# A change to a kernel

A Trainium2 kernel in raw Bass. Each change is traced through the code before it is run; then its result is given, and at the end why.

## The inputs

From the reference program:

~~~python
D_MODEL = 2048
BATCH = 1
SEQ = 256
DEPTH = 1
N_MIXERS = 3
CHUNK = 128
A_WIDTH = D_MODEL
A_HEADS = 8
A_HEAD_DIM = A_WIDTH // A_HEADS
B_WIDTH = D_MODEL
B_GROUPS = 4
B_GROUP_DIM = B_WIDTH // B_GROUPS
POOL_WINDOWS = (2, 4, 8, 16)
C_WIDTH = D_MODEL
CONV_WIDTH = 31
N_EXPERTS = 16
N_GROUPS = 4
EXPERTS_PER_GROUP = N_EXPERTS // N_GROUPS
TOP_K = 2
D_EXPERT = D_MODEL // 2
EXPERT_BLOCK = 128
RMS_EPS = 1e-6
LN_EPS = 1e-5
kernel_name = 'hybrid_gmlp_pool_conformer_grouped_moe'
_drawn_inputs = setup_inputs
def setup_inputs(seed: int = 0) -> dict:
    key = jax.random.key(seed)
    ks = iter(jax.random.split(key, 32))
    nrm = lambda shape, scale: jax.random.normal(next(ks), shape, jnp.float32) * scale
    na, nb, nc = (len(range(m, DEPTH, N_MIXERS)) for m in range(N_MIXERS))
    out_scale = (2.0 * DEPTH) ** -0.5
    return {
        'x': nrm((BATCH, SEQ, D_MODEL), 1.0),
        'norm_mix_g': 1.0 + nrm((DEPTH, D_MODEL), 0.05),
        'norm_ffn_g': 1.0 + nrm((DEPTH, D_MODEL), 0.05),
        'final_g': 1.0 + nrm((D_MODEL,), 0.05),
        'a_w_in': nrm((na, D_MODEL, 2 * A_WIDTH), D_MODEL ** -0.5),
        'a_v_gain': 1.0 + nrm((na, A_WIDTH), 0.05),
        'a_w_s': nrm((na, A_HEADS, CHUNK, CHUNK), 0.5 * CHUNK ** -0.5),
        'a_b_s': 1.0 + nrm((na, A_HEADS, CHUNK), 0.1),
        'a_w_out': nrm((na, A_WIDTH, D_MODEL), A_WIDTH ** -0.5 * out_scale),
        'b_w_in': nrm((nb, D_MODEL, B_WIDTH), D_MODEL ** -0.5),
        'b_w_grp': nrm((nb, B_GROUPS, B_GROUP_DIM, B_GROUP_DIM), B_GROUP_DIM ** -0.5),
        'b_b_grp': nrm((nb, B_GROUPS, B_GROUP_DIM), 0.02),
        'b_scale': 1.0 + nrm((nb, B_WIDTH), 0.1),
        'b_w_out': nrm((nb, B_WIDTH, D_MODEL), B_WIDTH ** -0.5 * out_scale),
        'c_w_in': nrm((nc, D_MODEL, 2 * C_WIDTH), D_MODEL ** -0.5),
        'c_dw_w': nrm((nc, CONV_WIDTH, C_WIDTH), CONV_WIDTH ** -0.5),
        'c_dw_b': nrm((nc, C_WIDTH), 0.02),
        'c_ln_g': 1.0 + nrm((nc, C_WIDTH), 0.05),
        'c_ln_b': nrm((nc, C_WIDTH), 0.02),
        'c_w_out': nrm((nc, C_WIDTH, D_MODEL), C_WIDTH ** -0.5 * out_scale),
        'router_w': nrm((D_MODEL, N_EXPERTS), D_MODEL ** -0.5),
        'router_b': nrm((N_EXPERTS,), 0.01),
        'moe_w_gate': nrm((DEPTH, N_EXPERTS, D_MODEL, D_EXPERT), D_MODEL ** -0.5),
        'moe_w_up': nrm((DEPTH, N_EXPERTS, D_MODEL, D_EXPERT), D_MODEL ** -0.5),
        'moe_w_down': nrm((DEPTH, N_EXPERTS, D_EXPERT, D_MODEL), D_EXPERT ** -0.5 * out_scale),
    }
def setup_inputs(seed=0):
    import zlib
    import numpy as np
    out = dict(_drawn_inputs(seed))
    spreads = {}
    factors = {}
    for name, (base, spread) in spreads.items():
        noise = np.random.default_rng([zlib.crc32(name.encode()), seed]).standard_normal(out[name].shape)
        drawn = base * np.exp(spread * noise) if base else spread * noise
        out[name] = __import__('jax').numpy.asarray(drawn.astype(out[name].dtype))
    for name, factor in factors.items():
        out[name] = (out[name] * factor).astype(out[name].dtype)
    return out
~~~

## The kernel

This version passes the check below. Parts that the changes do not touch are left out, as marked.

~~~python
import concourse.bass as bass
from concourse import mybir
from contextlib import ExitStack
def hybrid_trunk_kernel(nc, x_in, norm_mix_g, norm_ffn_g, final_g, a_w_in, a_v_gain, a_w_s, a_b_s,
                        a_w_out, router_w, router_b, w_gate, w_up, w_down, out):
    f32, f32r, bf16, i32 = mybir.dt.float32, mybir.dt.float32r, mybir.dt.bfloat16, mybir.dt.int32
    ALU = mybir.AluOpType
    ACT = mybir.ActivationFunctionType
    AX = mybir.AxisListType
    P = 128
    SEQ, D = x_in.shape[1], x_in.shape[2]
    NB = SEQ // P
    KD = D // P
    HEADS, CHUNK = a_w_s.shape[1], a_w_s.shape[2]
    HD = D // HEADS
    E, F = w_gate.shape[1], w_gate.shape[3]
    GROUPS = 4
    PER_GROUP = E // GROUPS
    TOK = 64
    BANK = 512
    PIECE = 1024
    SLOTS = 10
    ITEM_DOUBLES = 12
    PLAIN = 14
    HALF = 2048
    PIECE_UNITS = KD // 2
    PIECES_IN, PIECES_OUT = 2 * D // PIECE, D // PIECE
    PIECES = PIECES_IN + PIECES_OUT
    V_PARTS = (SEQ // P) * (D // BANK)
    GU = 8
    MORE = 8
    MAX_ITEMS = E + MORE
    RMS_EPS = 1e-6
    BIG = 1e30
    TINY = 1.2e-38
    QUAD = 32
    SET_OF = [0, 1, 0, 1, 1, 0]
    FAR = 1024.0
    with ExitStack() as ctx:
        def sb(name, shape, dt=f32, at=ctx):
            return at.enter_context(nc.sbuf_tensor(name, shape, dt))
        def sem(name):
            return ctx.enter_context(nc.semaphore(name))
# ... lines 44 to 70 left out
        before = sb("before", [P, P], bf16, at=tables)
# ... lines 72 to 74 left out
        q_idx = sb("q_idx", [P, MORE, 1], at=tables)
        fold = sb("fold", [P, E], at=tables)
        tok_i = sb("tok_i", [P, 2 * TOK], i32, at=tables)
        e_idx = sb("e_idx", [P, 1, E], at=tables)
        e_i = sb("e_i", [P, E], i32, at=tables)
        later_i = sb("later_i", [P, PER_GROUP, PER_GROUP], i32, at=tables)
        wins_from = sb("wins_from", [P, 1, PER_GROUP, PER_GROUP], at=tables)
        expd = sb("expd", [P, NB, E], at=tables)
        sel = sb("sel", [P, NB * GROUPS, PER_GROUP], at=tables)
        red = sb("red", [P, NB, 8], at=tables)
        diff = sb("diff", [P, NB * GROUPS, PER_GROUP, PER_GROUP], at=tables)
        beaten = sb("beaten", [P, NB * GROUPS, PER_GROUP], at=tables)
        top_sel = sb("top_sel", [P, NB * GROUPS, PER_GROUP], at=tables)
        gscore = sb("gscore", [P, NB, GROUPS], at=tables)
        gdiff = sb("gdiff", [P, NB, GROUPS, GROUPS], at=tables)
        gbeaten = sb("gbeaten", [P, NB * GROUPS, 1], at=tables)
        gpick = sb("gpick", [P, NB * GROUPS, 1], at=tables)
        assigned = sb("assigned", [P, NB, E], bf16, at=tables)
        wsel = sb("wsel", [P, NB, E], at=tables)
        extra = sb("extra", [P, 1, E], at=tables)
        upto = sb("upto", [P, 1, E], at=tables)
        start = sb("start", [P, 1, E], at=tables)
        ids_f = sb("ids_f", [P, MAX_ITEMS], at=tables)
        tables.close()
        sil = sb("sil", [P, BANK])
        hid = sil
        hid_t = sil[:, :].rearrange("p (f t) -> p f t", f=4)
        place = sb("place", [P, NB, 2 * TOK])
        back = sb("back", [P, SEQ])
        xg_b = sb("xg_b", [P, KD // 2, TOK])
        def xg(k):
            return xg_a[:, k, :] if k < KD // 2 else xg_b[:, k - KD // 2, :]
        blocks = sb("blocks", [P, 8, 2 * HALF])
        v = blocks[:, 5, :].rearrange("p (n d) -> p n d", n=NB)
        u = blocks[:, 6, :].rearrange("p (n d) -> p n d", n=NB)
        z = blocks[:, 5:7, :].rearrange("p h (n d) -> p h n d", n=NB)
        h2_t = blocks[:, 6, :].rearrange("p (k n) -> p k n", k=KD)
        gain_bc = blocks[:, 7, 0:D]
        ws_t = blocks[:, 7, D:D + HEADS * CHUNK].rearrange("p (h s) -> p h s", h=HEADS)
        scratch = blocks[:, 6, :]
        ws_raw = scratch[:, 0:HEADS * CHUNK].rearrange("p (h s) -> p h s", h=HEADS)
        xg_t = scratch[:, 1024:2048].rearrange("p (b k n) -> p b k n", b=2, k=2)
        vec_raw = scratch[0:KD + HEADS, 2048:2176]
        def raw_unit(j):
            return blocks[:, j // 2, j % 2 * HALF:(j % 2 + 1) * HALF]
        mix = ExitStack()
        act_hi = sb("act_hi", [P, KD, SEQ], f32r, at=mix)
        act_lo = sb("act_lo", [P, KD, SEQ], f32r, at=mix)
        w_hi = sb("w_hi", [P, 2, PIECE], f32r, at=mix)
        w_lo = sb("w_lo", [P, 2, PIECE], f32r, at=mix)
        mix.close()
        acc = sb("acc", [P, NB, D])
        late = sb("late", [P, 2, 2 * HALF])
        bank = [ctx.enter_context(nc.psum_tensor(f"bank{b}", [P, BANK], f32)) for b in range(8)]
        x_loaded = [sem(f"x_loaded{b}") for b in range(4)]
        first_x_loaded = sem("first_x_loaded")
        first_slab_loaded = sem("first_slab_loaded")
        vecs_loaded = sem("vecs_loaded")
        ws_loaded = sem("ws_loaded")
        router_loaded = sem("router_loaded")
        gain_loaded = sem("gain_loaded")
        unit_loaded = [sem(f"unit_loaded{j}") for j in range(PIECE_UNITS)]
        double_loaded = [sem(f"double_loaded{r}") for r in range(SLOTS)]
        loaded_again = [sem(f"loaded_again{r}") for r in range(2)]
        ident_ready = sem("ident_ready")
        ws_masked = sem("ws_masked")
        vecs_transposed = sem("vecs_transposed")
        vecs_ready = sem("vecs_ready")
        x_transposed = sem("x_transposed")
        x_scaled = sem("x_scaled")
        act_hi_ready = sem("act_hi_ready")
        act_ready = sem("act_ready")
        ws_transposed = sem("ws_transposed")
        ws_ready = sem("ws_ready")
        hi_split = sem("hi_split")
        tile_split = sem("tile_split")
        tile_used = sem("tile_used")
        half_done = sem("half_done")
        sq_done = sem("sq_done")
        sq_v_done = sem("sq_v_done")
        roots_done = sem("roots_done")
        norm_chain = sem("norm_chain")
        rinv_ready = sem("rinv_ready")
        z_ready = sem("z_ready")
        v_ready = sem("v_ready")
        mixed = sem("mixed")
        gated = sem("gated")
        gated_t = sem("gated_t")
        h2_ready = sem("h2_ready")
        h2_transposed = sem("h2_transposed")
        h2_t_ready = sem("h2_t_ready")
        consts_ready = sem("consts_ready")
        pool_step = sem("pool_step")
        rwg_ready = sem("rwg_ready")
        logits_done = sem("logits_done")
        quarters_done = sem("quarters_done")
        quarter_ready = sem("quarter_ready")
        shift_ready = sem("shift_ready")
        exp_done = sem("exp_done")
        assigned_ready = sem("assigned_ready")
        ranks_done = sem("ranks_done")
        count_ready = sem("count_ready")
        tables_ready = sem("tables_ready")
        row_a_ready = sem("row_a_ready")
        row_b_ready = sem("row_b_ready")
        row_transposed = sem("row_transposed")
        chain = sem("chain")
        acc_set = sem("acc_set")
        pick_ready = sem("pick_ready")
        place_ready = sem("place_ready")
        gathered = sem("gathered")
        xg_ready = sem("xg_ready")
        step_done = sem("step_done")
        sil_ready = sem("sil_ready")
        hid_ready = sem("hid_ready")
        hid_transposed = sem("hid_transposed")
        hid_t_ready = sem("hid_t_ready")
        y_ready = sem("y_ready")
        last_y_half_done = sem("last_y_half_done")
        last_y_ready = sem("last_y_ready")
        place_transposed = sem("place_transposed")
        back_ready = sem("back_ready")
        scattered = sem("scattered")
        acc_added = sem("acc_added")
        out_ready = sem("out_ready")
        stored = sem("stored")
        w_in_v = a_w_in[0].rearrange("(k p) c -> p k c", p=P)
        w_out_v = a_w_out[0].rearrange("(k p) c -> p k c", p=P)
        gate_v = w_gate[0].rearrange("e (j p s) c -> p e j (s c)", p=P, s=4)
        up_v = w_up[0].rearrange("e (j p s) c -> p e j (s c)", p=P, s=4)
        down_v = w_down[0].rearrange("e (j p s) c -> p e j (s c)", p=P, s=2)
        x_v = x_in[0].rearrange("(b p) d -> p b d", p=P)
        out_v = out[0].rearrange("(b p) d -> p b d", p=P)
        FIRST = [4, 5, 7, 0, 1, 2, 3, 8, 9, 6]
        def slot(r):
            at = FIRST[r]
            return blocks[:, at, :] if at < 8 else late[:, at - 8, :]
        LOOP_SLOT = [8, 9, 0, 1, 2, 3, 8, 9, 4, 5, 6, 7]
        LOOP_FREE = [6 - 12, 7 - 12, 4 - 12, 5 - 12, 6 - 12, 7 - 12, 0, 1, 8 - 12, 9 - 12, 10 - 12, 11 - 12]
        LAST_SLOT = [0, 1, 2, 3, 8, 9, 4, 5, 6, 7, 0, 1]
        LAST_FREE = [2 - 12, 3 - 12, 4 - 12, 5 - 12, 6 - 12, 7 - 12, 8 - 12, 9 - 12, 10 - 12, 11 - 12, 0, 1]
        BEFORE_LOOP = [len([q for q in range(PLAIN * ITEM_DOUBLES) if q % SLOTS == r]) for r in range(SLOTS)]
        def slot_of(i, unit, last=False):
            if isinstance(i, int):
                return (i * ITEM_DOUBLES + unit) % SLOTS
            return (LAST_SLOT if last else LOOP_SLOT)[unit]
        def load_of(i, unit, last=False):
            r = slot_of(i, unit, last)
            if isinstance(i, int):
                return double_loaded[r], 16 * ((i * ITEM_DOUBLES + unit) // SLOTS + 1)
            if not last and unit in (6, 7):
                return loaded_again[unit - 6], i * 16 + 16 * (1 - PLAIN)
            own = 2 if last and unit >= SLOTS else 1
            return double_loaded[r], i * 16 + 16 * (BEFORE_LOOP[r] - PLAIN + own)
        final_gain = slot(2)[:, 0:D]
        block = ctx.enter_context(nc.Block())
        @block.sync
        def _(sp):
            sp.dma_start(vec_raw[0:KD, :], norm_mix_g[0].rearrange("(k p) -> k p", p=P)).then_inc(vecs_loaded, 16)
            sp.dma_start(vec_raw[KD:KD + HEADS, :], a_b_s[0]).then_inc(vecs_loaded, 16)
            def load_x(c):
                cols = slice(c * BANK, (c + 1) * BANK)
                sp.dma_start(x[:, :, cols], x_v[:, :, cols]).then_inc(x_loaded[c], 16)
            first = 2 * P
            sp.dma_start(x[:, :, 0:first], x_v[:, :, 0:first]).then_inc(first_x_loaded, 16)
            sp.dma_start(raw_unit(0)[:, 0:PIECE], w_in_v[:, 0, D:D + PIECE]).then_inc(first_slab_loaded, 16)
            sp.dma_start(x[:, :, first:BANK], x_v[:, :, first:BANK]).then_inc(x_loaded[0], 16)
            sp.dma_start(raw_unit(0)[:, PIECE:2 * PIECE], w_in_v[:, 1, D:D + PIECE]).then_inc(unit_loaded[0], 16)
            load_x(1)
            for p in range(PIECES):
                for j in range(0 if p else 1, PIECE_UNITS):
                    if p >= 1:
                        sp.wait_ge(tile_split, KD * (p - 1) + 2 * j + 2)
                    if p < PIECES_IN:
                        c = ((p + 2) % PIECES_IN) * PIECE
                        src = w_in_v[:, 2 * j:2 * j + 2, c:c + PIECE]
                    else:
                        c = (p - PIECES_IN) * PIECE
                        src = w_out_v[:, 2 * j:2 * j + 2, c:c + PIECE]
                    sp.dma_start(raw_unit(j).rearrange("p (k c) -> p k c", k=2), src)\
                      .then_inc(unit_loaded[j], 16)
                    if p == 0 and j < 3:
                        load_x(j + 1)
                if p == 0:
                    sp.dma_start(ws_raw, a_w_s[0].rearrange("h t s -> t h s")).then_inc(ws_loaded, 16)
                if p == 1:
                    sp.dma_start(gain_bc, a_v_gain.to_broadcast([P, D])).then_inc(gain_loaded, 16)
                if p == 2:
                    sp.dma_start(rw[:, :, :].rearrange("p (m s) e -> p m (s e)", s=4),
                                 router_w.rearrange("(m p s) e -> p m (s e)", p=P, s=4)).then_inc(router_loaded, 16)
                    sp.dma_start(rb[:, 0, :], router_b.rearrange("(a e) -> a e", a=1).to_broadcast([P, E]))\
                      .then_inc(router_loaded, 16)
                    sp.dma_start(ffn_gain[:, :].rearrange("p (m s) -> p m s", s=4),
                                 norm_ffn_g[0].rearrange("(m p s) -> p m s", p=P, s=4)).then_inc(router_loaded, 16)
            def load_double(expert, unit, r, loaded):
                if unit < GU:
                    src = (gate_v, up_v)[unit % 2][:, expert, unit // 2, :]
                else:
                    src = down_v[:, expert, unit - GU, :]
                dst = slot(r)
                if not isinstance(expert, int):
                    dst = dst.unsqueeze(1)
                sp.dma_start(dst, src).then_inc(loaded, 16)
            for q in range(PLAIN * ITEM_DOUBLES):
                r = q % SLOTS
                if q >= SLOTS:
                    sp.wait_ge(step_done, q - SLOTS + 1)
                elif q == 1:
                    sp.wait_ge(mixed, HEADS)
                elif FIRST[q] < 4:
                    sp.wait_ge(tile_split, KD * (PIECES - 1) + 4 * FIRST[q] + 4)
                elif FIRST[q] == 8:
                    sp.wait_ge(tile_used, KD * PIECES)
                elif FIRST[q] == 6:
                    sp.wait_ge(quarters_done, 1)
                load_double(q // ITEM_DOUBLES, q % ITEM_DOUBLES, r, double_loaded[r])
            sp.wait_ge(tables_ready, 1)
            last_item = sp.value_load(before_last[0:1, 0:1], min_val=E - 2, max_val=MAX_ITEMS - 2) + 1
            def expert_of(i):
                return bass.ds(sp.value_load(item_expert[0:1, bass.ds(i, 1)], min_val=0, max_val=E - 1), 1)
            with sp.Fori(PLAIN, last_item) as i:
                expert = expert_of(i)
                for unit in range(ITEM_DOUBLES):
                    sp.wait_ge(step_done, i * ITEM_DOUBLES + (LOOP_FREE[unit] + 1))
                    load_double(expert, unit, slot_of(i, unit), load_of(i, unit)[0])
            expert = expert_of(last_item)
            for unit in range(ITEM_DOUBLES):
                sp.wait_ge(step_done, last_item * ITEM_DOUBLES + (LAST_FREE[unit] + 1))
                load_double(expert, unit, slot_of(last_item, unit, last=True), double_loaded[LAST_SLOT[unit]])
            sp.wait_ge(step_done, last_item * ITEM_DOUBLES + 3)
            sp.dma_start(final_gain, final_g.rearrange("(a d) -> a d", a=1).to_broadcast([P, D]))\
              .then_inc(gain_loaded, 16)
            for n in range(2 * NB):
                b, c = n // 2, n % 2 * PIECE
                sp.wait_ge(out_ready, n + 1)
                sp.dma_start(out_v[:, b, c:c + PIECE], acc[:, b, c:c + PIECE]).then_inc(stored, 16)
            sp.wait_ge(stored, 16 * 2 * NB)
        @block.gpsimd
        def _(pool):
            nc.gpsimd.memset(ident[:, :], 0.0).then_inc(pool_step, 1)
            nc.gpsimd.memset(eps[:, :], RMS_EPS).then_inc(pool_step, 1)
            pool.wait_ge(pool_step, 2)
            nc.gpsimd.affine_select(out=ident[:, :], in_=ident[:, :], compare_op=ALU.not_equal, fill=1.0,
                                    base=0, pattern=[[-1, P]], channel_multiplier=1).then_inc(ident_ready, 1)
            pool.wait_ge(ws_loaded, 16)
            nc.gpsimd.affine_select(out=ws_raw, in_=ws_raw, compare_op=ALU.is_ge, fill=0.0, base=0,
                                    pattern=[[0, HEADS], [-1, CHUNK]], channel_multiplier=1).then_inc(ws_masked, 1)
            nc.gpsimd.memset(rwg[:, :, :], 0.0).then_inc(consts_ready, 1)
            nc.gpsimd.memset(ones[:, :], 1.0).then_inc(pool_step, 1)
            nc.gpsimd.memset(ones_row[:, :], 1.0).then_inc(pool_step, 1)
            nc.gpsimd.memset(before[:, :], 1.0).then_inc(pool_step, 1)
            nc.gpsimd.iota(tok_i[:, :], pattern=[[0, 2], [1, TOK]], base=0, channel_multiplier=0).then_inc(pool_step, 1)
            nc.gpsimd.iota(e_i[:, :], pattern=[[1, E]], base=0, channel_multiplier=0).then_inc(pool_step, 1)
            nc.gpsimd.iota(later_i[:, :, :], pattern=[[-1, PER_GROUP], [1, PER_GROUP]], base=0,
                           channel_multiplier=0).then_inc(pool_step, 1)
            nc.gpsimd.iota(q_i[:, :], pattern=[[1, MORE]], base=0, channel_multiplier=0).then_inc(pool_step, 1)
            pool.wait_ge(pool_step, 9)
            nc.gpsimd.affine_select(out=before[:, :], in_=before[:, :], compare_op=ALU.is_gt, fill=0.0, base=0,
                                    pattern=[[1, P]], channel_multiplier=-1).then_inc(pool_step, 1)
            pool.wait_ge(pool_step, 10)
            nc.gpsimd.affine_select(out=before[:, :], in_=before[:, :], compare_op=ALU.not_equal, fill=FAR, base=0,
                                    pattern=[[1, P]], channel_multiplier=-1).then_inc(consts_ready, 1)
            nc.gpsimd.tensor_copy(tok_of[:, :], tok_i[:, :]).then_inc(consts_ready, 1)
            nc.gpsimd.tensor_copy(e_idx[:, 0, :], e_i[:, :]).then_inc(consts_ready, 1)
            nc.gpsimd.tensor_scalar(wins_from[:, 0, :, :], later_i[:, :, :], 0.0, -TINY, ALU.is_lt, ALU.mult)\
              .then_inc(consts_ready, 1)
            nc.gpsimd.tensor_copy(q_idx[:, :, 0], q_i[:, :]).then_inc(consts_ready, 1)
            nc.gpsimd.memset(rank_of[:, :, :], -FAR).then_inc(consts_ready, 1)
            nc.gpsimd.memset(weight_of[:, :, :], 0.0).then_inc(consts_ready, 1)
        @block.scalar
        def _(act):
            act.wait_ge(vecs_transposed, 1)
            nc.scalar.copy(vec_cols[:, :], bank[0][:, 0:KD + HEADS]).then_inc(vecs_ready, 1)
            for g in range(KD // 2):
                act.wait_ge(x_scaled, g + 1)
                nc.scalar.copy(act_hi[:, 2 * g:2 * g + 2, :], xg_t[:, g % 2, :, :]).then_inc(act_hi_ready, 1)
            act.wait_ge(first_x_loaded, 16)
            for c in range(4):
                act.wait_ge(x_loaded[c], 16)
            for b in range(NB):
                nc.scalar.activation(v[:, b, :], x[:, b, :], ACT.Square, accum_out=ss[:, b:b + 1]).then_inc(sq_done, 1)
            act.wait_ge(sq_done, NB)
            nc.scalar.activation(root[:, 0:2], ss[:, 0:2], ACT.Sqrt, bias=eps[:, 0:1], scale=1.0 / D)\
              .then_inc(roots_done, 1)
            def gelu_piece(p):
                half, c0 = p // 2, p % 2 * PIECE
                act.wait_ge(tile_used, KD * (p + 1))
                for c in range(2):
                    for b in range(NB):
                        last = nc.scalar.activation(z[:, half, b, c0 + c * BANK:c0 + (c + 1) * BANK],
                                                    bank[4 * (p % 2) + 2 * c + b][:, :], ACT.Gelu_apprx_tanh,
                                                    scale=rinv[:, b:b + 1])
                        last.then_inc(z_ready, 1)
# ... lines 368 to 382 left out
            def high_halves(heads):
                for h in heads:
                    act.wait_ge(gated_t, h + 1)
                    nc.scalar.copy(act_hi[:, 2 * h:2 * h + 2, :].rearrange("p k n -> p (k n)"), bank[h % 4][:, :])\
                      .then_inc(act_hi_ready, 1)
            high_halves(range(4))
            gelu_piece(3)
            high_halves(range(4, HEADS))
            def h2_by_features(half):
                for g in range(4 * half, 4 * half + 4):
                    act.wait_ge(h2_transposed, g + 1)
                    nc.scalar.copy(h2_t[:, 2 * g:2 * g + 2, :].rearrange("p k n -> p (k n)"), bank[4 + g % 4][:, :])\
                      .then_inc(h2_t_ready, 1)
# ... lines 396 to 416 left out
            last_item = act.value_load(before_last[0:1, 0:1], min_val=E - 2, max_val=MAX_ITEMS - 2) + 1
            def item(i, last=False):
                act.wait_ge(place_transposed, i + 1)
                nc.scalar.copy(back[:, :], bank[5][:, 0:SEQ]).then_inc(back_ready, 1)
                if not last:
                    act.wait_ge(gathered, i * 2 + 3)
                    nc.scalar.copy(x_row, bank[6][:, :]).then_inc(row_a_ready, 1)
                act.wait_ge(step_done, i * ITEM_DOUBLES + GU)
                nc.scalar.activation(sil[TOK:P, :], bank[0][0:TOK, :], ACT.Silu).then_inc(sil_ready, 1)
                nc.scalar.activation(sil[0:TOK, :], bank[1][TOK:P, :], ACT.Silu).then_inc(sil_ready, 1)
                act.wait_ge(hid_transposed, i + 1)
                nc.scalar.copy(hid_t[:, :, :].rearrange("p f t -> p (f t)"), bank[4][:, :]).then_inc(hid_t_ready, 1)
                if last:
                    act.wait_ge(last_y_half_done, 1)
                    nc.scalar.copy(y[:, 0, :], bank[2][:, :]).then_inc(y_ready, 1)
                else:
                    act.wait_ge(step_done, (i + 1) * ITEM_DOUBLES)
                    nc.scalar.copy(y[:, 0, :], bank[2][:, :])
                    nc.scalar.copy(y[:, 1, :], bank[3][:, :]).then_inc(y_ready, 1)
# ... lines 436 to 457 left out
        def _(dve):
            V = nc.vector
            links = [0]
            def link(ins):
                links[0] += 1
                ins.then_inc(chain, 1)
                dve.wait_ge(chain, links[0])
            def split_tile(piece, k, tiles_before=None):
                n = piece * KD + k
                raw = raw_unit(k // 2)[:, (k % 2) * PIECE:(k % 2 + 1) * PIECE]
                if tiles_before is not None and k < 2:
                    dve.wait_ge((first_slab_loaded, unit_loaded[0])[k], 16)
                elif k % 2 == 0:
# ... lines 471 to 478 left out
            def scale_x(g):
                dve.wait_ge(x_transposed, g + 1)
                if g >= 2:
                    dve.wait_ge(act_ready, g - 1)
                gain = vec_cols[:, 2 * g:2 * g + 2].unsqueeze(2).to_broadcast([P, 2, SEQ])
                V.tensor_tensor(xg_t[:, g % 2, :, :], bank[4 + g % 4][:, :].rearrange("p (k n) -> p k n", k=2), gain,
                                ALU.mult).then_inc(x_scaled, 1)
            def low_half_of_x(g):
                dve.wait_ge(act_hi_ready, g + 1)
                V.tensor_tensor(act_lo[:, 2 * g:2 * g + 2, :], xg_t[:, g % 2, :, :],
                                act_hi[:, 2 * g:2 * g + 2, :].bitcast(f32), ALU.subtract).then_inc(act_ready, 1)
# ... lines 490 to 503 left out
            def scale_v(part):
                b, cols = part % NB, slice(part // NB * BANK, (part // NB + 1) * BANK)
                V.scalar_tensor_tensor(out=v[:, b, cols], in0=v[:, b, cols], scalar=rinv[:, 2 + b:3 + b],
                                       in1=gain_bc[:, cols], op0=ALU.mult, op1=ALU.mult).then_inc(v_ready, 1)
            def gate_head(h):
                dve.wait_ge(mixed, h + 1)
                for b in range(NB):
                    cols = slice(h * HD, (h + 1) * HD)
                    last = V.scalar_tensor_tensor(out=u[:, b, cols], in0=bank[h % 4][:, b * HD:(b + 1) * HD],
                                                  scalar=vec_cols[:, KD + h:KD + h + 1],
                                                  in1=u[:, b, cols], op0=ALU.add, op1=ALU.mult)
                last.then_inc(gated, 1)
            def low_half(h):
                dve.wait_ge(act_hi_ready, KD // 2 + h + 1)
                V.tensor_tensor(act_lo[:, 2 * h:2 * h + 2, :].rearrange("p k n -> p (k n)"), bank[h % 4][:, :],
                                act_hi[:, 2 * h:2 * h + 2, :].rearrange("p k n -> p (k n)").bitcast(f32),
                                ALU.subtract).then_inc(act_ready, 1)
            def add_residual(piece, c, blocks=range(NB)):
                for b in blocks:
                    at = (piece - PIECES_IN) * PIECE + c * BANK
                    V.tensor_tensor(x[:, b, at:at + BANK], x[:, b, at:at + BANK],
                                    bank[4 * SET_OF[piece] + 2 * c + b][:, :], ALU.add).then_inc(h2_ready, 1)
# ... lines 526 to 622 left out
            def take_half(n, g):
                dve.wait_ge(row_transposed, 2 * n + (g + 1))
                dst = (xg_a, xg_b)[g][:, :, :].rearrange("p (h s) t -> p s h t", h=2)
                gain = ffn_gain[:, 8 * g:8 * g + 8].rearrange("p (h s) -> p s h", h=2)
                V.tensor_tensor(dst, bank[6 + g][:, :].rearrange("p (s h t) -> p s h t", s=4, h=2),
                                gain.unsqueeze(3).to_broadcast([P, 4, 2, TOK]), ALU.mult).then_inc(xg_ready, 1)
            count = bank[3][:, 0:E]
            link(V.tensor_scalar(extra[:, 0, :], count, TOK + 0.5, None, ALU.is_gt))
            for n in range(2, SEQ // TOK):
                link(V.scalar_tensor_tensor(out=extra[:, 0, :], in0=count, scalar=n * TOK + 0.5,
                                            in1=extra[:, 0, :], op0=ALU.is_gt, op1=ALU.add))
            link(V.tensor_tensor_scan(upto[:, 0, :], ones_row[:, :], extra[:, 0, :], 0.0, ALU.mult, ALU.add))
# ... lines 635 to 661 left out
            def add_back(scattered_before, parts=range(8)):
                for j in parts:
                    b, c = j // 4, j % 4
                    dve.wait_ge(scattered, scattered_before + (j + 1))
                    cols = slice(c * BANK, (c + 1) * BANK)
                    V.tensor_tensor(acc[:, b, cols], acc[:, b, cols], bank[5 + j % 3][:, :], ALU.add)\
                     .then_inc(acc_added, 1)
            dve.wait_ge(tables_ready, 1)
            last_item = dve.value_load(before_last[0:1, 0:1], min_val=E - 2, max_val=MAX_ITEMS - 2) + 1
            dve.wait_ge(acc_set, NB)
            def take_second_row(n):
                dve.wait_ge(gathered, n * 2 + 2)
                dve.wait_ge(row_transposed, n * 2 + 1)
                V.tensor_copy(x_row, bank[7][:, :]).then_inc(row_b_ready, 1)
            def item(i, first=False, last=False):
                if not last:
                    for b in range(NB):
                        ins = V.tensor_scalar(pick[:, b, :], tok_of[:, 0:TOK], rank_of[:, b, bass.ds(i + 1, 1)],
                                              rinv[:, 4 + b:5 + b], ALU.is_equal, ALU.mult)
                    ins.then_inc(pick_ready, 1)
                for b in range(NB):
                    ins = V.tensor_scalar(place[:, b, :], tok_of[:, :], rank_of[:, b, bass.ds(i, 1)],
                                          weight_of[:, b, bass.ds(i, 1)], ALU.is_equal, ALU.mult)
                ins.then_inc(place_ready, 1)
                if not first:
                    add_back((i - 1) * 8)
                dve.wait_ge(sil_ready, i * 2 + 1)
                V.tensor_tensor(hid[TOK:P, :], sil[TOK:P, :], bank[0][TOK:P, :], ALU.mult)
                dve.wait_ge(sil_ready, i * 2 + 2)
                V.tensor_tensor(hid[0:TOK, :], sil[0:TOK, :], bank[1][0:TOK, :], ALU.mult).then_inc(hid_ready, 1)
                if last:
                    dve.wait_ge(step_done, (i + 1) * ITEM_DOUBLES)
                    V.tensor_copy(y[:, 1, :], bank[3][:, :]).then_inc(last_y_ready, 1)
                else:
                    take_second_row(i + 1)
                    take_half(i + 1, 0)
                    take_half(i + 1, 1)
# ... lines 699 to 704 left out
            def finish(b, c):
                cols = slice(c * PIECE, (c + 1) * PIECE)
                V.scalar_tensor_tensor(out=acc[:, b, cols], in0=acc[:, b, cols], scalar=rinv[:, b:b + 1],
                                       in1=final_gain[:, cols], op0=ALU.mult, op1=ALU.mult).then_inc(out_ready, 1)
            def take_root(b):
                dve.wait_ge(roots_done, 4 + b)
                V.reciprocal(rinv[:, b:b + 1], root[:, 4 + b:5 + b]).then_inc(rinv_ready, 1)
                dve.wait_ge(rinv_ready, 4 + b)
# ... lines 713 to 722 left out
        def _(pe):
            T = nc.tensor
            pe.wait_ge(ident_ready, 1)
            def keep_warm(bank_no, products):
                for _ in range(products):
                    T.matmul(bank[bank_no][:, 0:P], ident[:, :], ident[:, :], start=True, stop=True)
            pe.wait_ge(vecs_loaded, 32)
            rows = KD + HEADS
            T.transpose(bank[0][:, 0:rows], vec_raw, ident[0:rows, 0:rows]).then_inc(vecs_transposed, 1)
            def transpose_pair(dst, src, g):
                for s in range(2):
                    for b in range(NB):
                        k = 2 * g + s
                        last = T.transpose(dst[:, s * SEQ + b * P:s * SEQ + (b + 1) * P],
                                           src[:, b, k * P:(k + 1) * P], ident[:, :])
                return last
            def every(step, cols, s):
                return cols.rearrange("p (n s) -> p s n", s=step)[:, s, :]
            def transpose_h2_pair(dst, g):
                for s in range(2):
                    for b in range(NB):
                        last = T.transpose(dst[:, s * SEQ + b * P:s * SEQ + (b + 1) * P],
                                           every(4, x[:, b, g // 2 * BANK:(g // 2 + 1) * BANK], g % 2 * 2 + s), ident[:, :])
                return last
            for g in range(2):
                pe.wait_ge((first_x_loaded, x_loaded[0])[g], 16)
                transpose_pair(bank[4 + g], x, g).then_inc(x_transposed, 1)
            def project_columns(bank_set, k, c, blocks=range(NB)):
                for b in blocks:
                    dst = bank[4 * bank_set + 2 * c + b][:, :]
                    hi, lo = (t[:, k, b * P:(b + 1) * P] for t in (act_hi, act_lo))
                    wh, wl = (t[:, k % 2, c * BANK:(c + 1) * BANK] for t in (w_hi, w_lo))
                    T.matmul(dst, hi, wh, start=(k == 0), stop=False)
                    T.matmul(dst, hi, wl, start=False, stop=False)
                    last = T.matmul(dst, lo, wh, start=False, stop=(k == KD - 1))
                return last
            def project_slab(bank_set, k):
                for c in range(2):
                    last = project_columns(bank_set, k, c)
                last.then_inc(tile_used, 1)
# ... lines 763 to 790 left out
            def mix_heads(heads):
                for h in heads:
                    for b in range(NB):
                        last = T.matmul(bank[h % 4][:, b * HD:(b + 1) * HD], ws_t[:, h, :],
                                        v[:, b, h * HD:(h + 1) * HD], start=True, stop=True)
                    last.then_inc(mixed, 1)
# ... lines 797 to 810 left out
            for k in range(KD):
                if 2 <= k < 6:
                    pe.wait_ge(gated, k + 3)
                    transpose_pair(bank[k - 2], u, k + 2).then_inc(gated_t, 1)
                if k >= 8 and k % 2 == 0:
                    pe.wait_ge(act_ready, KD // 2 + k // 2 + 1)
                pe.wait_ge(tile_split, 4 * KD + k + 1)
# ... lines 818 to 832 left out
            project_columns(final_set, KD - 1, 1, blocks=[0]).then_inc(half_done, 1)
            project_columns(final_set, KD - 1, 1, blocks=[1]).then_inc(tile_used, 2)
            pe.wait_ge(h2_t_ready, 4)
            for g in range(4):
                if g % 2 == 0:
                    pe.wait_ge(h2_ready, 6 + g)
                transpose_h2_pair(bank[4 + g], 4 + g).then_inc(h2_transposed, 1)
            pe.wait_ge(h2_ready, 8)
            pe.wait_ge(rwg_ready, 1)
            for k in range(KD):
                if k >= 8 and k % 2 == 0:
                    pe.wait_ge(h2_t_ready, k // 2 + 1)
                q = k % 4
                last = T.matmul(bank[0][q * QUAD:(q + 1) * QUAD, 0:SEQ], rwg[:, k, :], h2_t[:, k, :],
                                start=(k < 4), stop=(k >= KD - 4), tile_position=(0, q * QUAD))
            last.then_inc(quarters_done, 1)
            pe.wait_ge(quarter_ready, 1)
            pe.wait_ge(rwg_ready, 2)
            for b in range(NB):
                last = T.matmul(bank[1][:, b * E:(b + 1) * E], quarter[:, b * P:(b + 1) * P], fold[:, :],
                                start=True, stop=True)
            last.then_inc(logits_done, 1)
            keep_warm(4, 20)
            pe.wait_ge(assigned_ready, 1)
            flat = assigned[:, :, :].rearrange("p b e -> p (b e)")
            T.matmul(bank[2][:, 0:NB * E], before[:, :], flat, start=True, stop=False)
            T.matmul(bank[2][:, E:2 * E], ones[:, :], assigned[:, 0, :], start=False, stop=True)
            for b in range(NB):
                last = T.matmul(bank[3][:, 0:E], ones[:, :], assigned[:, b, :], start=(b == 0), stop=(b == NB - 1))
            last.then_inc(ranks_done, 1)
            def gather(jj):
                for b in range(NB):
                    for h in range(2):
                        c = 2 * jj + h
                        last = T.matmul(bank[6 + jj][h * TOK:(h + 1) * TOK, :], pick[:, b, :],
                                        x[:, b, c * BANK:(c + 1) * BANK], start=(b == 0), stop=(b == NB - 1))
                last.then_inc(gathered, 1)
            def transpose_rows(n, jj):
                pe.wait_ge((row_a_ready, row_b_ready)[jj], n + 1)
                for s in range(4):
                    last = T.transpose(bank[6 + jj][:, s * P:(s + 1) * P], every(4, x_row, s), ident[:, :])
                last.then_inc(row_transposed, 1)
            def scatter(added_before, parts, last=False):
                for j in parts:
                    b, jj, h = j // 4, j % 4 // 2, j % 2
                    if last and j == 2:
                        pe.wait_ge(last_y_ready, 1)
                    if j >= 3:
                        pe.wait_ge(acc_added, added_before + (j - 2))
                    T.matmul(bank[5 + j % 3][:, :], back[h * TOK:(h + 1) * TOK, b * P:(b + 1) * P],
                             y[h * TOK:(h + 1) * TOK, jj, :], start=True, stop=True).then_inc(scattered, 1)
            keep_warm(4, 4)
            pe.wait_ge(pick_ready, 1)
            gather(0)
            keep_warm(4, 3)
            transpose_rows(0, 0)
            keep_warm(4, 5)
            pe.wait_ge(count_ready, 1)
            last_item = pe.value_load(before_last[0:1, 0:1], min_val=E - 2, max_val=MAX_ITEMS - 2) + 1
            def item(i, first=False, last=False):
                def gate_or_up(unit):
                    r = slot_of(i, unit, last)
                    pe.wait_ge(*load_of(i, unit, last))
                    for s in range(4):
                        for c in range(2):
                            at = TOK * ((unit + c) % 2)
                            ins = T.matmul(bank[c][at:at + TOK, :], xg(unit // 2 * 4 + s),
                                            slot(r)[:, s * F + c * BANK:s * F + (c + 1) * BANK],
                                            start=(unit < 2 and s == 0), stop=(unit >= GU - 2 and s == 3))
                    ins.then_inc(step_done, 1)
                pe.wait_ge(xg_ready, i * 2 + 1)
                gate_or_up(0)
                if first:
                    gather(1)
                else:
                    pe.wait_ge(y_ready, i)
                    pe.wait_ge(back_ready, i)
                    pe.wait_ge(xg_ready, i * 2 + 2)
                for unit in range(1, 4):
                    if not first:
                        scatter((i - 1) * 8, (2 * unit - 2, 2 * unit - 1))
                    gate_or_up(unit)
                    if first and unit == 1:
                        transpose_rows(0, 1)
                if not first:
                    scatter((i - 1) * 8, (6, 7))
                if first:
                    pe.wait_ge(xg_ready, 2)
                gate_or_up(4)
                gate_or_up(5)
                if not first:
                    pe.wait_ge(acc_added, i * 8)
                pe.wait_ge(place_ready, i + 1)
                for b in range(NB):
                    ins = T.transpose(bank[5][:, b * P:(b + 1) * P], place[:, b, :], ident[:, :])
                ins.then_inc(place_transposed, 1)
                if not last:
                    pe.wait_ge(pick_ready, i + 2)
                    gather(0)
                gate_or_up(6)
                gate_or_up(7)
                if not last:
                    gather(1)
                    transpose_rows(i + 1, 0)
                pe.wait_ge(hid_ready, i + 1)
                for f in range(4):
                    ins = T.transpose(bank[4][:, f * P:(f + 1) * P],
                                      every(2, hid[:, f // 2 * SEQ:(f // 2 + 1) * SEQ], f % 2), ident[:, :])
                ins.then_inc(hid_transposed, 1)
                if not last:
                    transpose_rows(i + 1, 1)
                pe.wait_ge(hid_t_ready, i + 1)
                for unit in range(GU, ITEM_DOUBLES):
                    r, j = slot_of(i, unit, last), unit - GU
                    pe.wait_ge(*load_of(i, unit, last))
                    split = last and j == 3
                    for first_col in ((0, 2) if split else (0,)):
                        for s in range(2):
                            hidden = hid_t[:, j % 2 * 2 + s, TOK:P] if j < 2 else hid_t[:, j % 2 * 2 + s, 0:TOK]
                            for c in range(first_col, first_col + 2 if split else 4):
                                at = TOK * (c % 2)
                                ins = T.matmul(bank[2 + c // 2][at:at + TOK, :], hidden,
                                               slot(r)[:, s * D + c * BANK:s * D + (c + 1) * BANK],
                                               start=(j == 0 and s == 0), stop=(j == 3 and s == 1))
                        if split and first_col == 0:
                            ins.then_inc(last_y_half_done, 1)
                    ins.then_inc(step_done, 1)
            item(0, first=True)
            for i in range(1, PLAIN):
                item(i)
            with pe.Fori(PLAIN, last_item) as i:
                item(i)
            item(last_item, last=True)
            pe.wait_ge(y_ready, last_item + 1)
            pe.wait_ge(back_ready, last_item + 1)
            scatter(last_item * 8, range(8), last=True)
_INS = ['x', 'norm_mix_g', 'norm_ffn_g', 'final_g', 'a_w_in', 'a_v_gain', 'a_w_s', 'a_b_s', 'a_w_out',
        'router_w', 'router_b', 'moe_w_gate', 'moe_w_up', 'moe_w_down']
def kernel(**inputs):
    import numpy as np
    import concourse.bacc as bacc
    from concourse.bass_utils import run_bass_kernel_spmd
    nc = bacc.Bacc("TRN2", target_bir_lowering=False, num_devices=1)
    arrays, args = {}, []
    for name in _INS:
        a = np.ascontiguousarray(inputs[name])
        arrays[f"in_{name}"] = a
        args.append(nc.dram_tensor(f"in_{name}", a.shape, mybir.dt.from_np(a.dtype), kind="ExternalInput").ap())
    shape = inputs['x'].shape
    args.append(nc.dram_tensor("out", shape, mybir.dt.float32, kind="ExternalOutput").ap())
    hybrid_trunk_kernel(nc, *args)
    r = run_bass_kernel_spmd(nc, [arrays], core_ids=[0])
    return r.results[0]["out"]
~~~

## The check

Each version is built for the chip and then run in the instruction-level simulator with its race detector on. The run must end, and the outputs must be finite and agree with the reference within bounds. A version can fail by a data race, a semaphore race, a deadlock, NaN or inf, wrong values, a read of memory that it has not written, or a refusal by the build. The simulator fills memory that was never written with NaN and refuses most reads of bytes that still belong to an earlier tile.

## Change 1, to the kernel above

~~~diff
--- before.py
+++ after.py
@@ -134,8 +134,8 @@
         router_loaded = sem("router_loaded")
         gain_loaded = sem("gain_loaded")
         unit_loaded = [sem(f"unit_loaded{j}") for j in range(PIECE_UNITS)]
-        double_loaded = [sem(f"double_loaded{r}") for r in range(SLOTS)]
-        loaded_again = [sem(f"loaded_again{r}") for r in range(2)]
+        double_loaded = [[sem(f"double_loaded{r}_{half}") for half in range(2)] for r in range(SLOTS)]
+        loaded_again = [[sem(f"loaded_again{r}_{half}") for half in range(2)] for r in range(2)]
         ident_ready = sem("ident_ready")
         ws_masked = sem("ws_masked")
         vecs_transposed = sem("vecs_transposed")
@@ -274,7 +274,9 @@
                 dst = slot(r)
                 if not isinstance(expert, int):
                     dst = dst.unsqueeze(1)
-                sp.dma_start(dst, src).then_inc(loaded, 16)
+                for half in range(2):
+                    cols = slice(half * HALF, (half + 1) * HALF)
+                    sp.dma_start(dst[..., cols], src[..., cols]).then_inc(loaded[half], 16)
             for q in range(PLAIN * ITEM_DOUBLES):
                 r = q % SLOTS
                 if q >= SLOTS:
@@ -892,8 +894,10 @@
             def item(i, first=False, last=False):
                 def gate_or_up(unit):
                     r = slot_of(i, unit, last)
-                    pe.wait_ge(*load_of(i, unit, last))
+                    loaded, count = load_of(i, unit, last)
                     for s in range(4):
+                        if s % 2 == 0:
+                            pe.wait_ge(loaded[s // 2], count)
                         for c in range(2):
                             at = TOK * ((unit + c) % 2)
                             ins = T.matmul(bank[c][at:at + TOK, :], xg(unit // 2 * 4 + s),
@@ -944,10 +948,12 @@
                 pe.wait_ge(hid_t_ready, i + 1)
                 for unit in range(GU, ITEM_DOUBLES):
                     r, j = slot_of(i, unit, last), unit - GU
-                    pe.wait_ge(*load_of(i, unit, last))
+                    loaded, count = load_of(i, unit, last)
                     split = last and j == 3
                     for first_col in ((0, 2) if split else (0,)):
                         for s in range(2):
+                            if first_col == 0:
+                                pe.wait_ge(loaded[s], count)
                             hidden = hid_t[:, j % 2 * 2 + s, TOK:P] if j < 2 else hid_t[:, j % 2 * 2 + s, 0:TOK]
                             for c in range(first_col, first_col + 2 if split else 4):
                                 at = TOK * (c % 2)
~~~

### Trace

1. The diff, hunk by hunk.
   - Hunk 1: `double_loaded` becomes 10 lists of 2 semaphores, and `loaded_again` becomes 2 lists of 2.
   - Hunk 2: `load_double` issues two DMAs per slot, columns 0:2048 and 2048:4096, each adding 16 to `loaded[half]`.
   - Hunk 3: `gate_or_up` waits `loaded[0]` at s=0 and `loaded[1]` at s=2, ahead of matmuls into banks 0 and 1.
   - Hunk 4: the down units wait `loaded[s]` when `first_col == 0`, ahead of matmuls into banks 2 and 3.

2. Semaphore budget. The declarations before the change hold 10 for the x, slab, vector, ws, router and gain loads (`x_loaded` counts 4), 8 `unit_loaded`, 10 + 2 for the slots, and 62 single ones from `ident_ready` to `stored`: 92. Afterwards there are 104. The Trainium skill's overview gives 256 per NeuronCore. The names differ (`double_loaded0_0`, `loaded_again0_0`), so nothing collides. No SBUF or PSUM is added.

3. Does every user of the lists receive a list? The plain loop passes `double_loaded[r]`, a pair. The Fori passes `load_of(i, unit)[0]`, which is `double_loaded[r]` or `loaded_again[unit - 6]`, again a pair. The last item passes `double_loaded[LAST_SLOT[unit]]`, a pair. On PE, both `wait_ge(*load_of(...))` sites were rewritten as `loaded, count = load_of(i, unit, last)` with an index. No other printed line touches them.

4. Shapes. `gate_v` has `(s c)` = 4 * 1024 = 4096 columns, and `down_v` has 2 * 2048 = 4096. With an int expert, `src` is [128, 4096] and `slot(r)` is [128, 4096]; both halves are [128, 2048], 8 KiB contiguous per partition. With a `bass.ds` expert, `src` is [128, 1, 4096] and `dst.unsqueeze(1)` matches; `[..., cols]` cuts the last dimension of each. The first non-unit dimension stays the 128 partitions. Descriptors per engine remain far below 65,535. The `...` index appears nowhere else in the printed code, so its acceptance by the access-pattern class is a residual uncertainty; the slice itself is ordinary.

5. Do the halves match what each matmul reads? Gate or up at s reads columns `s * 1024 + c * 512` to 512 further. For s=0: 0:1024; s=1: 1024:2048, both half 0. For s=2 and 3: 2048:4096, half 1. The new waits are at s=0 (`loaded[0]`) and s=2 (`loaded[1]`), so s=1 and s=3 are already covered on the same PE stream. Down at s reads `s * 2048 + c * 512` with c in 0..3, so s=0 is exactly half 0 and s=1 is half 1, guarded by `loaded[s]`.

6. The split unit, last item and j=3: does skipping the wait on the second pass leave a read open? The pass `first_col=0` runs s=0 with wait `loaded[0]`, then s=1 with wait `loaded[1]`. Only afterwards does `first_col=2` read the same slot. Both halves are landed by then, and no reload of slot 7 (unit 11 uses slot 1 by `LAST_SLOT`) intervenes: no load follows the last item except `final_gain` in slot 2. That closes it.

7. Counts in the plain region. Item 0 unit 0: slot 0, count 16; each half receives one increment of 16. Item 0 unit 10: slot 0, count 32. Item 13 unit 11 is q=167, slot 7, count 16 * 17 = 272; slot 7 has loads q=7, 17, ..., 167, which is 17. Each half counts as the old single semaphore did, because each load adds 16 to each half once.

8. Counts in the loop. `BEFORE_LOOP` is 17 for slots 0..7 and 16 for slots 8 and 9. At i=14, unit 0 is slot 8: 14*16 + 16*(16-14+1) = 272, the 17th load. Unit 6 is slot 8 through `loaded_again[0]`: 224 + 16*(1-14) = 16, the first. Unit 2 is slot 0: 288, the 18th. At i=15 as a loop trip each rises by 16. For last_item=15, unit 0 in slot 0 gives 240 + 16*4 = 304, the 19th load, and unit 10 gives 320, the 20th. Unit 4, slot 8, gives 240 + 48 = 288, the 18th (16 plain, one loop, one last). All reachable per half.

9. Could one half's semaphore be raised by a later load before PE has waited for the earlier one? The DMA page of the Trainium skill warns that two DMAs in flight on one semaphore can fill each other's count. Load q waits `step_done >= q - SLOTS + 1`. For q=10 that is 1, posted by the final matmul of unit 0, which sits after both waits of unit 0. So both half semaphores stand at 16 and have been waited before load 10 issues. For the loop, unit 6 waits `i*12 + 1`, after unit 0 used slot 8; its semaphore is `loaded_again[0]`, last waited in the preceding trip's unit 6, whose step precedes that. Next trip's unit 0 waits `i*12 - 5`, the completion of the former trip's unit 6. In the last item, unit 10 waits `last_item*12 + 1`, after unit 0 of slot 0. The two simultaneous DMAs of one load use different semaphores, so neither fills the other's 16.

10. Are the bytes free when either half is written? One wait stands before `load_double`, ahead of both DMAs on SP. Initial loads keep theirs: q=1 waits `mixed`, q=2 (block 7) issues after it, slots over `raw_unit` wait `tile_split`, q=7 waits `tile_used`, and q=9 waits `quarters_done`. The later `step_done` comes from PE's last matmul of the unit; the TensorE page states that matmuls complete in program order, so all four s reads, or both, are over. The split unit's `step_done` is likewise after its second pass. `split_tile` is partly left out, but its counts are not altered.

11. `final_gain` writes block 7 columns 0:2048, slot 2's half 0. Its wait is `last_item*12 + 3`, the end of unit 2, which is slot 2 in `LAST_SLOT`. Unit 2 has waited on both halves, so no DMA write to the block is outstanding.

12. Deadlock? SP issues half 1 directly after half 0 with no wait between, so PE stopping at s=2 or s=1 never holds back the DMA it needs. Stopping inside an accumulation changes no `start` or `stop` flag and no matmul order. The `ins` carrying `step_done` is still the last matmul. In the Fori, `count` is an expression of `i` used by two waits in the same trip, with `i` unchanged between them.

13. Weighing. The riskiest new access is the s=2 read of columns 2048:4096, closed by `pe.wait_ge(loaded[s // 2], count)`; the split second pass is closed by the waits of its first pass. Reuse is closed by `step_done`. No fault is found, and only acceptance of `...` remains less certain. The forecast is a pass.

Verdict before the run: it passes the check (chance of passing: 93 in 100).

### Result

The version passed the check. It also gave the right result on a Trainium2 chip.

## Why change 1 passed

A near version failed with a semaphore race:

~~~text
SemaphoreRace: PE (I-3483) waits for semaphore $118 double_loaded0 >= 16, which can be met by SP (I-153) (incremented it to 16) and also by SP (I-154) (incremented it to 32): on hardware the wait may pass after either.
~~~

From that version to this one (the hunks that bear on the fault; one other is left out):

~~~diff
--- before.py
+++ after.py
@@ -135,6 +135,6 @@
         gain_loaded = sem("gain_loaded")
         unit_loaded = [sem(f"unit_loaded{j}") for j in range(PIECE_UNITS)]
-        double_loaded = [sem(f"double_loaded{r}") for r in range(SLOTS)]
-        loaded_again = [sem(f"loaded_again{r}") for r in range(2)]
+        double_loaded = [[sem(f"double_loaded{r}_{half}") for half in range(2)] for r in range(SLOTS)]
+        loaded_again = [[sem(f"loaded_again{r}_{half}") for half in range(2)] for r in range(2)]
         ident_ready = sem("ident_ready")
         ws_masked = sem("ws_masked")
@@ -219,12 +219,12 @@
                 return (i * ITEM_DOUBLES + unit) % SLOTS
             return (LAST_SLOT if last else LOOP_SLOT)[unit]
-        def load_of(i, unit, half, last=False):
+        def load_of(i, unit, last=False):
             r = slot_of(i, unit, last)
             if isinstance(i, int):
-                return double_loaded[r], 32 * ((i * ITEM_DOUBLES + unit) // SLOTS) + 16 * (half + 1)
+                return double_loaded[r], 16 * ((i * ITEM_DOUBLES + unit) // SLOTS + 1)
             if not last and unit in (6, 7):
-                return loaded_again[unit - 6], i * 32 + (16 * (half + 1) - 32 * PLAIN)
-            own = 1 if last and unit >= SLOTS else 0
-            return double_loaded[r], i * 32 + (32 * (BEFORE_LOOP[r] - PLAIN + own) + 16 * (half + 1))
+                return loaded_again[unit - 6], i * 16 + 16 * (1 - PLAIN)
+            own = 2 if last and unit >= SLOTS else 1
+            return double_loaded[r], i * 16 + 16 * (BEFORE_LOOP[r] - PLAIN + own)
         final_gain = slot(2)[:, 0:D]
         block = ctx.enter_context(nc.Block())
@@ -277,5 +277,5 @@
                 for half in range(2):
                     cols = slice(half * HALF, (half + 1) * HALF)
-                    sp.dma_start(dst[..., cols], src[..., cols]).then_inc(loaded, 16)
+                    sp.dma_start(dst[..., cols], src[..., cols]).then_inc(loaded[half], 16)
             for q in range(PLAIN * ITEM_DOUBLES):
                 r = q % SLOTS
@@ -895,7 +895,8 @@
                 def gate_or_up(unit):
                     r = slot_of(i, unit, last)
+                    loaded, count = load_of(i, unit, last)
                     for s in range(4):
                         if s % 2 == 0:
-                            pe.wait_ge(*load_of(i, unit, s // 2, last))
+                            pe.wait_ge(loaded[s // 2], count)
                         for c in range(2):
                             at = TOK * ((unit + c) % 2)
@@ -948,9 +949,10 @@
                 for unit in range(GU, ITEM_DOUBLES):
                     r, j = slot_of(i, unit, last), unit - GU
+                    loaded, count = load_of(i, unit, last)
                     split = last and j == 3
                     for first_col in ((0, 2) if split else (0,)):
                         for s in range(2):
                             if first_col == 0:
-                                pe.wait_ge(*load_of(i, unit, s, last))
+                                pe.wait_ge(loaded[s], count)
                             hidden = hid_t[:, j % 2 * 2 + s, TOK:P] if j < 2 else hid_t[:, j % 2 * 2 + s, 0:TOK]
                             for c in range(first_col, first_col + 2 if split else 4):
~~~

The change could most easily have broken where two DMAs of one slot are in flight at once: `load_double` issues both halves with no wait between them. The line that keeps it right is `.then_inc(loaded[half], 16)`, with `pe.wait_ge(loaded[s // 2], count)` and `pe.wait_ge(loaded[s], count)` on PE. Each half has its own semaphore, so 16 per load can come only from that half.

The near version used one `double_loaded[r]` for both halves and waited for `16 * (half + 1)` more than the earlier loads. Its message names `double_loaded0 >= 16`, met by I-153 (to 16) and also by I-154 (to 32); these are likely the two halves of slot 0's first load. The rule is in the message and on the Trainium skill's DMA page: up to 16 engines each add 1, so increments of the second DMA can fill the first's count while part of the first half is still stale.

Between loads of one slot, `sp.wait_ge(step_done, q - SLOTS + 1)` and its `LOOP_FREE` and `LAST_FREE` forms hold the next pair until PE has passed both waits. The columns agree: gate or up `s` 0 and 1 read 0:2048, and 2 and 3 read 2048:4096; down `s` reads one half each.

The trace in hindsight. The forecast was right. Step 9 decided it, with step 5 for the columns: it names the DMA page's warning, gives each half its own semaphore, and shows that load q=10 waits for `step_done` 1, after both waits of unit 0.

Step 6 is false in its slot: "no reload of slot 7 (unit 11 uses slot 1". The split unit is unit 11, and `LAST_SLOT[11]` is 1, so slot 1 is the one that must not be reloaded. No weight load follows it, and `final_gain` goes to slot 2, so the conclusion stands.

The 92 and 104 semaphores, the 17 and 16 loads, and the counts 272, 288, 304 and 320 recount correctly. The result settles step 4's doubt about `...`. No verdict step rested on left-out lines.

To carry over. When one load is split into several DMAs in flight together and the consumer waits for each part, check that each part has its own semaphore. Check also that the next load of the same buffer is held until the consumer has passed every part's wait.
